# A change to a kernel

A Trainium2 kernel in Tile. Each change is traced through the code before it is run; then its result is given, and at the end why.

## The inputs

From the reference program:

~~~python
D_MODEL = 1024
BATCH = 1
SEQ = 256
DEPTH = 2
HEAD_DIM = 64
NSA_HEADS = 8
NSA_KV_HEADS = 2
NSA_GROUP = NSA_HEADS // NSA_KV_HEADS
MOBA_HEADS = 8
MIX_WIDTH = (NSA_HEADS + MOBA_HEADS) * HEAD_DIM
ROT_DIM = HEAD_DIM // 4
ROPE_THETA = 500000.0
CMP_LEN = 32
CMP_STRIDE = 16
CMP_HIDDEN = 256
SLC_BLOCK = 64
SLC_TOPN = 16
WINDOW = 512
MOBA_BLOCK = 256
MOBA_TOPK = 3
Q_BLOCK = 128
SLC_CHUNK = 128
MOBA_CHUNK = 32
D_FF = 2816
EPS = 1e-6
NEG = -1e30
FORCE_BONUS = 1e4
NSA_Q_COLS = NSA_HEADS * HEAD_DIM
NSA_KV_COLS = 3 * 2 * NSA_KV_HEADS * HEAD_DIM
NSA_GATE_COLS = NSA_HEADS * 3
MOBA_COLS = 3 * MOBA_HEADS * HEAD_DIM
IN_COLS = NSA_Q_COLS + NSA_KV_COLS + NSA_GATE_COLS + MOBA_COLS
RW_HEADS = 8
RW_HEAD_DIM = 64
RW_WIDTH = RW_HEADS * RW_HEAD_DIM
RW_DECAY_RANK = 64
RW_ICLR_RANK = 64
RW_GATE_RANK = 128
RW_COLS = 3 * RW_WIDTH + RW_DECAY_RANK + RW_ICLR_RANK + RW_GATE_RANK
RW_GN_EPS = 64e-5
RET_HEADS = 4
RET_QK_DIM = 64
RET_V_DIM = 128
RET_CHUNK = 128
def setup_inputs(seed=0):
    out = dict(first_inputs(seed))
    for name, value in second_inputs(seed + 1).items():
        if name != "x":
            out[name + "_2"] = value
    return out
def setup_inputs(seed=0):
    import zlib
    import numpy as np
    out = dict(_drawn_inputs(seed))
    spreads = {}
    factors = {'norm_ffn1': 3.579,
     'norm_mix': 4.318,
     'pos_ck': 8.0,
     'norm_ffn2': 4.128,
     'rw_w_up_2': 8.0,
     'rw_a0_2': 6.018,
     'rw_k_k_2': 4.867,
     'rw_k_a_2': 4.236,
     'rw_lnx_g_2': 5.402,
     'rw_lnx_b_2': 8.0,
     'sg_ln_g_2': 6.443,
     'sg_ln_b_2': 23.897,
     'ffn_conv_b_2': 4.942,
     'sg_b_2': 3.03}
    for name, (base, spread) in spreads.items():
        noise = np.random.default_rng([zlib.crc32(name.encode()), seed]).standard_normal(out[name].shape)
        drawn = base * np.exp(spread * noise) if base else spread * noise
        out[name] = __import__('jax').numpy.asarray(drawn.astype(out[name].dtype))
    for name, factor in factors.items():
        out[name] = (out[name] * factor).astype(out[name].dtype)
    return out
~~~

## The kernel

This version passes the check below. Parts that the changes do not touch are left out, as marked.

~~~python
import math
from contextlib import ExitStack
import numpy as np
import concourse.bass as bass
import concourse.tile as tile
from concourse import mybir
F32 = mybir.dt.float32
F32R = mybir.dt.float32r
BF16 = mybir.dt.bfloat16
U32 = mybir.dt.uint32
AF = mybir.ActivationFunctionType
ALU = mybir.AluOpType
AX = mybir.AxisListType
P = 128
D = 1024
S = 256
NT = 2
# ... lines 18 to 26 left out
def constants():
    f = np.float32
    c = {}
    i = np.arange(P)
    c["ident"] = np.eye(P)
    c["cmask"] = np.concatenate([np.zeros((P, P)), np.where(i[None, :] > i[:, None], NEG, 0.0)], 1)
    n = np.arange(16)
    t = np.arange(S).reshape(NT, P)
    ok = (16 * n[None, None] + 31 <= t[:, :, None]) & (n < 15)
    c["cneg"] = np.where(ok, 0.0, NEG).transpose(1, 0, 2).reshape(P, -1)
    c["c01"] = ok.astype(f).transpose(1, 0, 2).reshape(P, -1)
    c["bmask"] = (i[:, None] // 16 == np.arange(8)[None]).astype(f)
    def rope(inv):
        ang = np.arange(S, dtype=f)[:, None] * inv[None].astype(f)
        co, si = np.cos(ang), np.sin(ang)
        full = np.concatenate([co, co, -si, si], 1)
        return full.reshape(NT, P, -1).transpose(1, 0, 2).reshape(P, -1)
    c["rope1"] = rope(np.power(f(500000.0), -(np.arange(0, 16, 2, dtype=f) / f(16))))
    c["rope2"] = rope(f(1.0) / np.power(f(10000.0), np.linspace(0.0, 1.0, 32, dtype=f)))
    lg = np.log(1.0 - 2.0 ** (-5.0 - np.arange(4)))
    diff = i[None, :] - i[:, None]
    dec = np.where(diff[:, None] >= 0, np.exp(np.maximum(diff, 0)[:, None] * lg[None, :, None]), 0.0)
    c["rdec"] = (0.125 * dec).reshape(P, -1)
    c["rkdec"] = 0.125 * np.exp((127.0 - i)[:, None] * lg[None])
    qd = np.exp((i + 1.0)[None] * lg[:, None])
    c["rqdec"] = np.stack([np.repeat(qd[2 * a : 2 * a + 2], 64, axis=0) for a in range(2)], 1).reshape(P, -1)
    c["tri"] = -EM05 * ((i[:, None] <= i[None]).astype(f) - (i[:, None] <= 63))
    c["fcol"] = -EM05 * np.stack([i >= 64, i <= 63], 1)
    incl = (i[:, None] <= i[None]).astype(f)
# ... lines 56 to 61 stand in the diff
        o += v.shape[1]
        cols.append(v.astype(f))
    return np.ascontiguousarray(np.concatenate(cols, 1)), off
CST, COFF = constants()
UNIT = np.zeros((P, 16, 32), np.float32)
for _c in range(16):
    UNIT[:64, _c, _c] = 1.0
    UNIT[64:, _c, _c + 16] = 1.0
def lay_out(inputs):
    a = {k: np.asarray(v) for k, v in inputs.items()}
    out = {}
    out["cst"] = CST
    out["unit"] = UNIT.reshape(P, 512)
    out["x"] = a["x"].reshape(S, D)
    gs = [a[n][l].reshape(KD, P).T for n in NORMS for l in range(DEPTH)]
    out["gains"] = np.concatenate(gs, 1)
    out["pos"] = np.concatenate(
        [a[n][l].reshape(16, P).T for l in range(DEPTH) for n in ("pos_ck", "pos_cv")], 1
    )
    conv = np.concatenate([a["ffn_conv_w_2"], a["ffn_conv_b_2"][:, None]], 1)
# ... lines 82 to 84 left out
    out["rows"] = np.concatenate(
# ... lines 86 to 91 left out
    return {k: np.ascontiguousarray(v) for k, v in out.items()}
class Meter:
    def __init__(self):
        self.t = dict.fromkeys(("PE", "DVE", "ACT", "POOL", "SP"), 0.0)
        self.data, self.used, self.slot, self.cut, self.rings, self.last, self.func = {}, {}, {}, {}, {}, 0.0, None
# ... lines 97 to 101 left out
    def key(self, ap):
        name = ap.tensor.name
        div = self.cut.get(name)
        return name if div is None else (name, ap.offset // div % 2)
    def of(self, aps):
        return max((self.data.get(self.key(a), 0.0) for a in aps), default=0.0)
    def add(self, eng, op, args, kw):
        aps = [a for a in list(args) + list(kw.values()) if hasattr(a, "tensor") and hasattr(a, "free_size")]
        out = [a for a in (args[0] if args else kw.get("out"), kw.get("accum_out")) if a is not None]
        ins = [a for a in aps if all(a is not o for o in out)]
        start = max([self.t[eng]] + [self.data.get(self.key(a), 0.0) + 0.1 for a in ins]
                    + [self.slot.get(a.tensor.name, 0.0) for a in out])
        n = out[0].free_size()
        if op == "dma_start":
            self.t[eng] = start + (1.0 if eng == "POOL" else 0.05)
# ... lines 117 to 124 stand in the diff
                cost = (0.02 if op == "copy" else 0.06) + n * 0.00092
                func = args[2] if len(args) > 2 else None
                if func not in (None, AF.Copy, AF.Identity, AF.Square, self.func):
                    if (self.func, func) not in ((AF.Tanh, AF.Sigmoid), (AF.Sigmoid, AF.Tanh)):
                        cost += 1.3
                    self.func = func
            elif ALU.pow in args:
                cost = 0.3 + 0.16 * n
            else:
                cost = 0.04 + n * (0.0009 if op == "memset" else 0.0023)
            end = start + cost
            self.t[eng] = end
        for a in aps:
            name = a.tensor.name
            self.used[name] = max(self.used.get(name, 0.0), end)
        for a in out:
            k = self.key(a)
            self.data[k] = max(self.data.get(k, 0.0), end)
        if eng != "PE":
            self.last = max(self.last, end)
class Metered:
    def __init__(self, engine, name, meter):
        self.engine, self.name, self.meter = engine, name, meter
    def __getattr__(self, op):
        f = getattr(self.engine, op)
        def call(*args, **kw):
            self.meter.add(self.name, op, args, kw)
            return f(*args, **kw)
# ... lines 153 to 166 left out
NRAW, NSPLIT, AHEAD, PACE = 5, 6, 3, 1.0
class Builder:
    def __init__(self, tc, ctx, A, out):
        self.tc, self.A, self.out = tc, A, out
        self.meter = Meter()
        nc = self.nc = Engines(tc.nc, self.meter)
        self.cp = ctx.enter_context(tc.tile_pool(name="cp", bufs=1))
        self.wp = ctx.enter_context(tc.tile_pool(name="wp", bufs=NRAW))
        self.up = ctx.enter_context(tc.tile_pool(name="up", bufs=5))
# ... lines 176 to 182 left out
    def constants(self):
        nc, A = self.nc, self.A
# ... lines 185 to 187 left out
        self.ident = self.cp.tile([P, P], F32, name="ident")
# ... lines 189 to 192 left out
        for b in range(2):
            c = slice(b * 512, (b + 1) * 512)
            nc.sync.dma_start(self.x[0][:, c], A["x"][0:P, c])
            if b == 0:
                nc.scalar.dma_start(self.ident, A["cst"][:, 0:P])
                nc.scalar.dma_start(self.gains, A["gains"])
        nc.sync.dma_start(self.x[1], A["x"][P:2 * P])
        nc.vector.memset(self.mh, -0.5)
        nc.scalar.copy(self.small("warm", 8, 1), self.mh)
        nc.gpsimd.memset(self.dbd, 0.0)
        def rest():
            yield lambda: self.take_next >= 4
            nc.scalar.dma_start(self.cst, A["cst"][:, P:])
        self.begin(rest(), 0)
    def begin(self, gen, rank=0):
        self.tasks.append(Task(gen, rank))
        self.tasks.sort(key=lambda x: x.rank)
    def step(self, task):
        self.meter.last = self.meter.t["PE"]
# ... lines 212 to 216 left out
        if y is None:
            task.ready = self.meter.last + 0.1
        elif callable(y):
# ... lines 220 to 252 left out
    def c(self, name):
        o, n = COFF[name]
        return self.cst[:, o - P:o - P + n]
    def u(self, name, dt=F32, n=512):
        t = self.up.tile([P, n], dt, tag="u", bufs=NUNIT, name=name)
        return t
    def ps(self, name, tag="px"):
        bufs = 4 if tag == "px" else 2
        t = self.pp.tile([P, 512], F32, tag=tag, bufs=bufs, name=name)
        self.meter.new(t, tag, bufs)
        return t
    def small(self, name, n, bufs=4):
        return self.sp.tile([P, n], F32, tag=f"{name}", bufs=bufs, name=name)
    def bcast(self, ap, n):
        return bass.AP(tensor=ap.tensor, offset=ap.offset, ap=[[0, P], [1, n]])
    def row(self, l, name, n=512, o=0):
# ... lines 269 to 271 left out
    def fetch(self, freed, pace=BIG):
        nc = self.nc
        while True:
            did = False
            if self.dma_next < len(self.plan) and self.dma_next < self.split_next + NRAW:
                ap, k, n = self.plan[self.dma_next]
                raw = self.wp.tile([P, 1024], F32, tag="raw", bufs=NRAW, name="raw")
# ... lines 279 to 285 left out
            if (i < self.dma_next and i < self.take_next + AHEAD and i < freed + NSPLIT
                    and max(m["DVE"], m["ACT"]) < m["PE"] + pace):
                _, k, n = self.plan[i]
                m = k * n
                raw = self.raws.pop(i)
                h = self.wp.tile([P, 1024], F32R, tag="wh", bufs=NSPLIT, name="wh")
                lo = self.wp.tile([P, 1024], F32R, tag="wl", bufs=NSPLIT, name="wl")
# ... lines 293 to 312 left out
        per = max(1, 1024 // n)
# ... lines 314 to 326 left out
    def proj(self, xT, kn, n, evac, tag="ps", head=False):
        ps = [self.ps(f"pj{t}", tag) for t in range(NT)]
        per = max(1, 1024 // n)
        first = min(NSPLIT - 1, kn // per) if head else 1
# ... lines 331 to 333 left out
        while k0 < kn:
# ... lines 335 to 351 left out
            k0, first = k, 1
    def accum(self, hT, kn, after, scale=1.0, tail=NSPLIT - 1):
# ... lines 354 to 358 left out
                acc[t] = [self.ps(f"acc{t}{b}", ("ps", "pq")[t]) for b in range(2)]
# ... lines 360 to 395 left out
    def mean_sq(self, t):
        ss = self.small("ss", 2)
        for b in range(2):
            yield from self.have(t, b)
            self.nc.scalar.activation(self.u("junk", BF16), self.half(t, b), AF.Square, scale=1.0 / 32,
                                      accum_out=ss[:, b:b + 1])
        v, r = self.small("xv", 1), self.small("xr", 1, 6)
        self.nc.gpsimd.tensor_scalar(v, ss[:, 0:1], ss[:, 1:2], EPS, ALU.add, ALU.add)
# ... lines 404 to 412 left out
    def norm(self, t, gi, scaled=False):
        nc = self.nc
        F = "p (k f) -> p k f"
        diag = self.ident
        if scaled:
            r = yield from self.mean_sq(t)
            yield
            diag = self.u("diag", F32, P)
            nc.vector.tensor_scalar(diag, self.ident, r, None, ALU.mult)
            yield
        xg = []
        for i in range(2):
            yield from self.have(t, i)
            pt = self.ps("pt")
            for k in range(4):
                c = slice(k * P, (k + 1) * P)
                if scaled:
                    nc.tensor.matmul(pt[:, c], self.half(t, i)[:, c], diag, start=True, stop=True)
                else:
                    nc.tensor.transpose(pt[:, c], self.half(t, i)[:, c], diag)
            g = self.gains[:, gi * KD + i * 4:gi * KD + i * 4 + 4, None].to_broadcast([P, 4, P])
            xg.append(self.u("xg").rearrange(F, f=P))
            nc.vector.tensor_tensor(xg[i], pt.rearrange(F, f=P), g, ALU.mult)
            nc.scalar.copy(self.xh[:, i * 4:i * 4 + 4, t], xg[i])
        for i in range(2):
            c = slice(i * 4, i * 4 + 4)
            nc.vector.tensor_tensor(self.xl[:, c, t], xg[i], self.xh[:, c, t].bitcast(F32), ALU.subtract)
        self.ready_xT[t] = True
        if not scaled:
            yield
            self.rstd[t] = yield from self.mean_sq(t)
# ... lines 444 to 446 left out
    def turned(self, name, src, m=512):
        pt = self.ps("pt")
        for k in range(m // P):
            self.nc.tensor.transpose(pt[:, k * P:(k + 1) * P], src[:, k * P:(k + 1) * P], self.ident)
        h, lo = self.u(name + "h", F32R), self.u(name + "l", F32R)
        self.nc.scalar.copy(h[:, :m], pt[:, :m])
        yield
        self.nc.vector.tensor_tensor(lo[:, :m], pt[:, :m], h[:, :m].bitcast(F32), ALU.subtract)
        v = "p (k f) -> p k f"
        return h.rearrange(v, f=P), lo.rearrange(v, f=P)
# ... lines 457 to 461 left out
    def ffn(self, after):
        nc = self.nc
        hT = {}
        def turn(h, s, t, n):
            yield [h]
            hT[s // 512, t] = yield from self.turned("hT", h, n)
        for s in range(0, DFF, 512):
# ... lines 469 to 473 left out
            def up(t, p):
                h = self.u("h")
                nc.vector.scalar_tensor_tensor(h[:, :n], p[:, :n], self.rstd[t], sg[t][:, :n], ALU.mult, ALU.mult)
                self.begin(turn(h, s, t, n))
            self.proj(self.xT, KD, n, gate, "ps", s == 0)
            self.proj(self.xT, KD, n, up, "pq")
        def get(k, t):
            self.need(lambda: (k // 4, t) in hT)
            h, lo = hT[k // 4, t]
            return h[:, k % 4], lo[:, k % 4]
        self.accum(get, DFF // P, after, 0.5)
    def residual(self, t, b, acc, scale=1.0):
        xv = self.half(t, b)
        if scale == 1.0:
            self.nc.vector.tensor_tensor(xv, acc, xv, ALU.add)
        else:
            self.nc.vector.scalar_tensor_tensor(xv, acc, scale, xv, ALU.mult, ALU.add)
        self.halves[t] = b + 1
    def rope(self, v, t, name, nh, dim):
        nc = self.nc
        half = dim // 2
        r = self.c(name)[:, t * 2 * dim:(t + 1) * 2 * dim]
        def tab(o, n):
            return r[:, None, o:o + n].to_broadcast([P, nh, n])
        a = self.u("ropa")[:, :nh * dim].rearrange("p (h d) -> p h d", d=dim)
        b = self.u("ropb")[:, :nh * dim].rearrange("p (h d) -> p h d", d=dim)
        nc.vector.tensor_tensor(a, v[:, :, :dim], tab(0, dim), ALU.mult)
        nc.vector.tensor_tensor(b[:, :, :half], v[:, :, half:dim], tab(dim, half), ALU.mult)
        nc.vector.tensor_tensor(b[:, :, half:], v[:, :, :half], tab(dim + half, half), ALU.mult)
        nc.vector.tensor_tensor(v[:, :, :dim], a, b, ALU.add)
    def transpose4(self, name, src):
        pt = self.ps("pt")
        for k in range(4):
            self.nc.tensor.transpose(pt[:, k * P:(k + 1) * P], src[:, k * P:(k + 1) * P], self.ident)
# ... lines 508 to 542 stand in the diff
                    mn = self.small("mn", 2, 6)
                    for e in range(2):
                        c = slice(e * w, (e + 1) * w)
                        nc.vector.tensor_tensor_reduce(sm[:, c], ps[:, c], mask, op0=ALU.add, op1=ALU.min, scale=-0.125,
# ... lines 547 to 562 stand in the diff
            self.proj_plan(self.A["w_in"][l], 0, KD, c0, n)
        self.accum_plan(self.A["w_out"][l], 0, KD)
    def mixer1(self, l, after):
        nc, A = self.nc, self.A
        H64 = "p (h d) -> p h d"
        def group(name, n=512, m=None, then=None):
            r = []
            def evac(t, ps):
                r.append(self.u(name))
                nc.scalar.activation(r[t][:, :m or n], ps[:, :m or n], AF.Copy, scale=self.rstd[t])
                if then is not None:
# ... lines 574 to 597 stand in the diff
                yield [cds[t]]
# ... lines 599 to 675 stand in the diff
            self.rope(km[t].rearrange(H64, d=64), t, "rope1", 8, 16)
        qm = group("qm")
        for t in range(NT):
            self.rope(qm[t].rearrange(H64, d=64), t, "rope1", 8, 16)
        vm = group("vm")
        qmT, kmT = [], []
        def moba():
            yield lambda: (0, 1) in oT
            for t in range(NT):
# ... lines 685 to 719 stand in the diff
            h, lo = oT[k // 4, t]
# ... lines 721 to 728 stand in the diff
            self.wc.append(c)
    def compress(self, l, cT, kc_out, vc_out):
        nc, A = self.nc, self.A
        wk = self.u("wk")[:, :256].rearrange("p (a z d) -> p a z d", a=2, z=2)
        wv = self.u("wv")[:, :128].rearrange("p (a d) -> p a d", a=2)
# ... lines 734 to 761 stand in the diff
        for a in range(2):
            nc.tensor.matmul(pk[:, 0:32], wk[:, a].rearrange("p z d -> p (z d)"), hid[0][:, a], start=a == 0, stop=a == 1)
        for a in range(2):
            nc.tensor.matmul(pk[:, 64:128], hid[1][:, a], wv[:, a], start=a == 0, stop=a == 1)
        kc = self.u("kc")[:, :64].rearrange("p (g z n) -> p g z n", g=2, z=2)
        nc.gpsimd.memset(kc, 0.0)
        for z in range(2):
            nc.vector.tensor_copy(kc[z * 64:(z + 1) * 64, :, z], pk[z * 64:(z + 1) * 64, 0:32].rearrange("p (g n) -> p g n", g=2))
        vc = self.u("vc")
        nc.vector.tensor_tensor(vc.rearrange("p (h d) -> p h d", d=64), pk[:, None, 64:128].to_broadcast([P, 8, 64]),
                                self.c("bmask")[:, :, None].to_broadcast([P, 8, 64]), ALU.mult)
# ... lines 773 to 782 stand in the diff
                nc.tensor.matmul(sc[:, p * 32:(p + 1) * 32], qT[t][:, p], kc[0][:, p // 2].rearrange("p z n -> p (z n)"),
                                 start=True, stop=True)
            s = self.u("cs")[:, :P].rearrange(HN, n=16)
            neg = self.c("cneg")[:, None, t * 16:(t + 1) * 16].to_broadcast([P, 8, 16])
            one = self.c("c01")[:, None, t * 16:(t + 1) * 16].to_broadcast([P, 8, 16])
            nc.vector.scalar_tensor_tensor(s, sc[:, :P].rearrange(HN, n=16), 0.125, neg, ALU.mult, ALU.add)
            m = self.small("cm", 16, 2)
            nc.vector.tensor_reduce(m[:, :8], s, AX.X, ALU.max)
            nc.vector.tensor_tensor(s, s, m[:, :8, None].to_broadcast([P, 8, 16]), ALU.subtract)
            e = self.u("ce")
            ev = e[:, :P].rearrange(HN, n=16)
            nc.scalar.activation(ev, s, AF.Exp)
            nc.vector.tensor_tensor(ev, ev, one, ALU.mult)
            nc.vector.tensor_reduce(m[:, 8:16], ev, AX.X, ALU.add)
# ... lines 797 to 804 stand in the diff
            pt = self.ps("pt")
            nc.tensor.transpose(pt[:, :P], es[t][:, :P], self.ident)
            eT = self.u("eT")
            nc.scalar.copy(eT[:, :P], pt[:, :P])
# ... lines 809 to 818 stand in the diff
        yield
        for b in range(2):
            xv = self.half(t, b)
            self.nc.vector.scalar_tensor_tensor(xv, xv, r, g[b], ALU.mult, ALU.mult)
    def gain_row(self, name):
        g = [self.u("grow") for _ in range(2)]
        for b in range(2):
            self.nc.sync.dma_start(g[b], self.bcast(self.A[name][b * 512:(b + 1) * 512], 512))
        return g
    def conv_plan(self, l):
        w = self.A["ffn_w_up_2"][l]
        for f0 in range(0, DFF // P, 2):
# ... lines 831 to 833 left out
        self.accum_plan(self.A["ffn_w_down_2"][l], 0, DFF // P)
    def conv_ffn(self, l, after):
        nc, A = self.nc, self.A
        cv = self.u("conv")[:, :176].rearrange("p (k j) -> p k j", j=4)
        nc.sync.dma_start(cv, A["conv"][l].rearrange("p (k j) -> p k j", j=4))
        nk = DFF // P
        hT = {}
        for f0 in range(0, nk, 2):
            tags = ("ps", "pq") if f0 % 4 else ("px", "px")
            ps = {(half, f): self.ps("cf", tags[half]) for half in range(2) for f in range(2)}
            for k0 in (0, 4):
                for half in range(2):
# ... lines 846 to 848 left out
                    for f in range(2):
                        c = slice(f * P, (f + 1) * P)
                        for k in range(4):
                            self.mm3(ps[half, f][:, :S], wh[:, k, c], wl[:, k, c],
# ... lines 853 to 857 left out
            for f in range(2):
                self.begin(self.conv_gate(f0 + f, [ps[half, f] for half in range(2)], cv, hT))
        def get(k, t):
            self.need(lambda: k in hT)
            return [hT[k][:, o + t * P:o + (t + 1) * P] for o in (0, S)]
        self.accum(get, nk, after)
    def conv_gate(self, k, ps, cv, hT):
        nc = self.nc
        cs = self.u("cs")
        for half in range(2):
            pr = cv[:, half * (DFF // P) + k]
            o, c = ps[half][:, :S], cs[:, half * S:(half + 1) * S]
            nc.scalar.activation(c, o, AF.Identity, scale=pr[:, 2:3], bias=pr[:, 3:4])
        yield
        for half in range(2):
            pr = cv[:, half * (DFF // P) + k]
            o, c = ps[half][:, :S], cs[:, half * S:(half + 1) * S]
            nc.vector.scalar_tensor_tensor(c[:, 1:], o[:, :-1], pr[:, 1:2], c[:, 1:], ALU.mult, ALU.add)
            nc.vector.scalar_tensor_tensor(c[:, 2:], o[:, :-2], pr[:, 0:1], c[:, 2:], ALU.mult, ALU.add)
        yield
        nc.scalar.activation(cs[:, :S], cs[:, :S], AF.Silu)
        yield
        nc.vector.tensor_tensor(cs[:, :S], cs[:, :S], cs[:, S:], ALU.mult)
        h = self.u("h", F32R)
        nc.scalar.copy(h[:, :S], cs[:, :S])
        yield
        nc.vector.tensor_tensor(h[:, S:], cs[:, :S], h[:, :S].bitcast(F32), ALU.subtract)
        hT[k] = h
    def scaled(self, name, ps, t, n=512, func=AF.Copy):
# ... lines 887 to 889 left out
    def mixer2_plan(self, l):
        w_in, w_b = self.A["w_in_2"][l], self.A["w_branch_2"][l]
        def cols(c0, n=512):
            self.proj_plan(w_in, 0, KD, c0, n)
        def branch(b):
            for hf in range(2):
                self.proj_plan(w_b[b], 0, 4, hf * 512, 512)
# ... lines 897 to 903 left out
        self.accum_plan(self.A["w_out_2"][l], 0, KD)
    def shifted_mix(self, l, st, name, c0, n, eng):
# ... lines 906 to 916 left out
        def mix():
            for t in range(NT):
                yield [prev[t]]
                eng.tensor_tensor(prev[t][:, :n], prev[t][:, :n], p[t][:, :n], ALU.subtract)
                eng.tensor_tensor(prev[t][:, :n], prev[t][:, :n], mu[:, :n], ALU.mult)
                eng.tensor_tensor(p[t][:, :n], p[t][:, :n], prev[t][:, :n], ALU.add)
            yield
            st[name] = p
        self.begin(mix(), 0)
    def mixer2(self, l, after):
        nc, A = self.nc, self.A
# ... lines 928 to 941 left out
        def group(name, func=AF.Copy):
            r = []
            self.proj(self.xT, KD, 512, lambda t, ps: r.append(self.scaled(name, ps, t, 512, func)))
            return r
# ... lines 946 to 952 left out
        def branch(b, hf):
            def get(kk, t):
                self.need(lambda: (b, t) in yT)
                h, lo = yT[b, t]
# ... lines 957 to 965 left out
        GT = {}
# ... lines 967 to 977 left out
        def get(kk, t):
            self.need(lambda: (kk // 4, t) in GT)
            h, lo = GT[kk // 4, t]
            return h[:, kk % 4], lo[:, kk % 4]
        self.accum(get, KD, after, 1.0, 4)
    def retention(self, qk, rv, rg, done):
        nc = self.nc
        F = "p (k f) -> p k f"
# ... lines 986 to 988 left out
        kd = self.u("kd")
# ... lines 990 to 1004 left out
        qs = self.u("qs")[:, :256].rearrange(F, f=P)
        nc.vector.tensor_tensor(qs, qkT[1][:, 0:2], self.c("rqdec").rearrange(F, f=P), ALU.mult)
        yield
        for t in range(NT):
# ... lines 1009 to 1022 left out
            for par in range(2):
                p = self.ps("py")
# ... lines 1025 to 1032 left out
                for j in range(2):
                    h = 2 * j + par
                    nc.scalar.activation(y[:, h * P:(h + 1) * P], p[:, j * P:(j + 1) * P], AF.Square,
                                         accum_out=ss[:, h:h + 1])
# ... lines 1037 to 1045 left out
    def gating(self, l, su, sv, done):
        nc, A = self.nc, self.A
# ... lines 1048 to 1080 left out
    def rw_init(self, l, st):
        nc, A = self.nc, self.A
# ... lines 1083 to 1095 left out
    def rw_ranks(self, l, st):
# ... lines 1097 to 1101 left out
        for t in range(NT):
            pt = self.ps("pt")
# ... lines 1104 to 1144 left out
        st.update(a=a, g=g, fs=fs, pin=pin, pinv=pinv, pex=pex)
# ... lines 1146 to 1152 left out
    def rw_keys(self, l, st):
# ... lines 1154 to 1178 left out
        kr, BT, KT, Kh = [], [], [], []
# ... lines 1180 to 1186 left out
        for t in range(NT):
            BT.append(self.transpose4("BT", bh[t]))
            x = self.up.tile([P, 4, 2, P], F32, tag="kr", name="kr")
            kr.append(x)
            pt = self.ps("pt")
# ... lines 1192 to 1195 left out
        F = "p (k f) -> p k f"
# ... lines 1197 to 1203 left out
        for t in range(NT):
            for par in range(2):
# ... lines 1206 to 1211 left out
                pv = pL.rearrange(F, f=P)
# ... lines 1213 to 1222 left out
        Lc = self.up.tile([P, 32, 32], F32, tag="kr", name="Lc")
        src = sysd.rearrange("b y s t -> (b y) s t")
        for hf in range(2):
            nc.sync.dma_start(Lc[hf * 64:hf * 64 + 64], src)
        nc.gpsimd.memset(Lc.rearrange("p s t -> p (s t)")[:, 0::33], 1.0)
        T = self.u("T").rearrange("p (c t) -> p c t", c=16)
        nc.sync.dma_start(T, self.A["unit"].rearrange("p (c t) -> p c t", c=16))
        st.update(kr=kr, BT=BT, Bh=bh, off=off, Lc=Lc, T=T)
        for t in range(NT):
            sq, kh = self.u("sq"), self.u("kh")
# ... lines 1233 to 1240 left out
        st.update(KT=KT, Kh=Kh)
    def rw_queries(self, l, st):
# ... lines 1243 to 1245 left out
        r, pin, kr = st["r"], st["pin"], st["kr"]
# ... lines 1247 to 1250 left out
        for t in range(NT):
            pt = self.ps("pt")
# ... lines 1253 to 1269 left out
    def rw_products(self, l, st):
# ... lines 1271 to 1273 left out
        kr, BT, KT, v, mrb = (st[n] for n in ("kr", "BT", "KT", "v", "m"))
# ... lines 1275 to 1296 left out
        st.update(mrb=mrb, X=X, Y=Y)
    def rw_chain(self, l, st, done):
# ... lines 1299 to 1303 left out
        kr, off, T, Lc = (st[n] for n in ("kr", "off", "T", "Lc"))
        lnx = self.row(l, "lnx_g"), self.row(l, "lnx_b")
        tmp = self.u("Tt")
# ... lines 1307 to 1330 left out
        for t in range(NT):
# ... lines 1332 to 1349 left out
            if t == 0:
# ... lines 1351 to 1358 left out
                pv = pN.rearrange("p (j f) -> p j f", f=P)
# ... lines 1360 to 1400 left out
def phase_list():
    ph = []
# ... lines 1403 to 1409 left out
def emit(tc, A, out, upto=None):
# ... lines 1411 to 1465 left out
def kernel(**inputs):
# ... lines 1467 to 1470 left out
    A = {
# ... lines 1472 to 1478 left out
~~~

## The check

Each version is built for the chip and then run in the instruction-level simulator with its race detector on. The run must end, and the outputs must be finite and agree with the reference within bounds. A version can fail by a data race, a semaphore race, a deadlock, NaN or inf, wrong values, a read of memory that it has not written, or a refusal by the build. The simulator fills memory that was never written with NaN and refuses most reads of bytes that still belong to an earlier tile. Tile gives a tile its slot at its first write; tiles of one tag take their slots in the order in which the code first writes them, while other ready work may be reordered; a deadlock over slots is found when the kernel is built.

## Change 1, to the kernel above

~~~diff
--- before.py
+++ after.py
@@ -56,6 +56,8 @@
     strict = (i[:, None] < i[None]).astype(f)
     c["mk3"] = np.concatenate([incl, strict, incl], 1)
     c["moff"] = strict * (i[:, None] // 32 < i[None] // 32)
+    j = np.arange(64)
+    c["pair"] = (i[:, None] // 64 == j[None] // 32) & (i[:, None] % 32 == j[None] % 32)
     off, cols, o = {}, [], 0
     for k, v in c.items():
         off[k] = (o, v.shape[1])
@@ -117,8 +119,14 @@
             end = start + n * out[0].partition_size() * 4e-6 / 0.35 + 2.0
         else:
             if eng == "PE":
-                f = 2 if op == "transpose" else 4 if args[2].dtype == F32 else 1
-                cost = f * max(n, args[1].free_size() if f == 4 else 0) / 2400 + 0.003
+                m = args[1].free_size()
+                if op == "transpose":
+                    cost = n / 1200
+                elif args[2].dtype == F32:
+                    cost = max(n, m) / 600 * (1.0 if m > 64 else 0.6 if m > 32 else 0.3)
+                else:
+                    cost = max(n, 2 * m) / 2400
+                cost += 0.003
             elif eng == "DVE":
                 cost = 0.07 + max(a.free_size() for a in aps) / 960
             elif eng == "ACT":
@@ -508,35 +516,40 @@
         o = self.u(name)
         self.nc.scalar.copy(o, pt)
         return o.rearrange("p (k f) -> p k f", f=P)
-    def attend(self, jobs):
+    def attend(self, jobs, place, factor, fresh):
         nc = self.nc
         sms, pes, ptss = {}, {}, {}
-        for i in range(len(jobs) + 3):
-            if i >= 3:
-                t, units = jobs[i - 3]
-                for pts, (_, v, pv, _) in zip(ptss.pop(i - 3), units):
-                    out = pv()
-                    for e in range(2):
-                        for kb in range(t + 1):
-                            k = e * (t + 1) + kb
-                            nc.tensor.matmul(out[e], pts[:, k * P:(k + 1) * P], v(e, kb), start=kb == 0, stop=kb == t)
+        for i in range(len(jobs) + 4):
+            if i >= 4:
+                t, j, units = jobs[i - 4]
+                n = t + 1
+                pts = ptss.pop(i - 4)
+                for e in range(2):
+                    for kb in range(n):
+                        for u in range(2):
+                            k = e * n + kb
+                            nc.tensor.matmul(place(t, j, u, e), units[u][1](e, kb), pts[u][:, k * P:(k + 1) * P],
+                                             start=fresh and kb == 0, stop=kb == n - 1 and (fresh or e == 1),
+                                             skip_group_check=True)
             if 1 <= i <= len(jobs):
-                t, units = jobs[i - 1]
+                t, j, units = jobs[i - 1]
                 w = P * (t + 1)
                 pes[i - 1] = []
-                for (sm, mn), (_, _, _, sums) in zip(sms.pop(i - 1), units):
+                sums = self.small("sums", 4)
+                for u, (sm, mn) in enumerate(sms.pop(i - 1)):
                     pe = self.u("pe")
                     for e in range(2):
                         c = slice(e * w, (e + 1) * w)
                         nc.scalar.activation(pe[:, c], sm[:, c], AF.Exp, scale=-1.0, bias=mn[:, e:e + 1],
-                                             accum_out=sums()[e])
+                                             accum_out=sums[:, 2 * u + e:2 * u + e + 1])
                     pes[i - 1].append(pe)
+                pes[i - 1].append(sums)
             if i < len(jobs):
-                t, units = jobs[i]
+                t, j, units = jobs[i]
                 w = P * (t + 1)
                 mask = self.c("cmask")[:, 256 - w:256]
                 sms[i] = []
-                for score, _, _, _ in units:
+                for score, _ in units:
                     ps = self.ps("sc")
                     score(ps, w)
                     sm = self.u("sm")
@@ -547,16 +560,25 @@
                                                        scalar=BIG, accum_out=mn[:, e:e + 1])
                     sms[i].append((sm, mn))
             if 2 <= i <= len(jobs) + 1:
-                t, units = jobs[i - 2]
-                ptss[i - 2] = []
-                for pe in pes.pop(i - 2):
+                t, j, units = jobs[i - 2]
+                w = P * (t + 1)
+                *pe2, sums = pes[i - 2]
+                r = self.small("rsum", 4)
+                factor(t, j, r, sums)
+                for u, pe in enumerate(pe2):
+                    v = pe[:, :2 * w].rearrange("p (e f) -> p e f", e=2)
+                    nc.vector.tensor_tensor(v, v, r[:, 2 * u:2 * u + 2, None].to_broadcast([P, 2, w]), ALU.mult)
+            if 3 <= i <= len(jobs) + 2:
+                t, j, units = jobs[i - 3]
+                ptss[i - 3] = []
+                for pe in pes.pop(i - 3)[:2]:
                     n = 2 * (t + 1)
                     pt = self.ps("pt")
                     for k in range(n):
                         nc.tensor.transpose(pt[:, k * P:(k + 1) * P], pe[:, k * P:(k + 1) * P], self.ident)
                     pts = self.u("pts")
                     nc.scalar.copy(pts[:, :n * P], pt[:, :n * P])
-                    ptss[i - 2].append(pts)
+                    ptss[i - 3].append(pts)
             yield
     def mixer1_plan(self, l):
         for c0, n in ((512, 512), (1024, 280), (0, 512), (1816, 512), (1304, 512), (2328, 512)):
@@ -574,24 +596,24 @@
                     then(t, ps, r[t])
             self.proj(self.xT, KD, n, evac, "ps", name == "kv1")
             return r
-        cT = [self.up.tile([P, 3, S], F32, tag="kr", name="cT") for i in range(2)]
+        cT = [self.u("cT").rearrange("p (j g n) -> p j g n", j=16, g=2) for i in range(2)]
+        pos = self.small("pos", 32, 2)
+        nc.gpsimd.dma_start(pos, A["pos"][:, l * 32:(l + 1) * 32])
         for i in range(2):
-            nc.gpsimd.memset(cT[i], 0.0)
-            o = (l * 2 + i) * 16
-            pv = cT[i][:, 2, 0:32].rearrange("p (j z) -> p j z", z=2)[:, :, 0]
-            nc.gpsimd.dma_start(pv, A["pos"][:, o:o + 16])
-        cds, kds, gt = [], [], []
-        def twice(t, ps, kv):
-            cd = self.u("cd").rearrange("p (a z d) -> p a z d", z=2, d=64)
-            nc.gpsimd.tensor_copy(cd, kv[:, 0:256].rearrange(H64, d=64)[:, :, None, :].to_broadcast([P, 4, 2, 64]))
-            cds.append(cd)
+            nc.gpsimd.memset(cT[i][:, 8:16, :, 15:16], 0.0)
+        gt = []
         def gates(t, ps, kv):
             g = self.small("gate", 24, 2)
             nc.scalar.activation(g, ps[:, 256:280], AF.Sigmoid, scale=self.rstd[t])
             gt.append(g.rearrange("p (h c) -> p h c", c=3))
-        kv1 = group("kv1", then=twice)
-        kT, qT, qrT, kc, vc = [], [], [], [], []
-        o_nsa = [self.u("onsa") for t in range(NT)]
+        cds, kds = [], []
+        def twice(o, src, n):
+            nc.gpsimd.tensor_copy(o, src.rearrange(H64, d=64)[:, :, None, :].to_broadcast([P, n, 2, 64]))
+        def doubled(t, ps, kv):
+            cds.append(self.u("cd").rearrange("p (a z d) -> p a z d", z=2, d=64))
+            twice(cds[t], kv[:, 0:256], 4)
+        kv1 = group("kv1", then=doubled)
+        kc, vc, qT, kh, kl, qst = [], [], [], [], [], {}
         oT = {}
         def keys():
             for t in range(NT):
@@ -599,77 +621,102 @@
                 pt = self.ps("pt")
                 for k in range(4):
                     nc.tensor.transpose(pt[:, k * P:(k + 1) * P], cds[t][:, k].rearrange("p z d -> p (z d)"), self.ident)
-                pv = pt.rearrange("p (i g f) -> p i g f", i=2, g=2)
+                pv = pt.rearrange("p (i g n j z) -> p i z j g n", i=2, g=2, n=8, z=2)
                 for i in range(2):
-                    nc.scalar.copy(cT[i][0:64, 0:2, t * P:(t + 1) * P], pv[0:64, i])
-                    if t == 0:
-                        nc.scalar.copy(cT[i][64:128, 0:2, 0:P - 1], pv[64:128, i, :, 1:])
-                    else:
-                        nc.scalar.copy(cT[i][64:128, 0:2, P - 1:2 * P - 1], pv[64:128, i])
+                    for z in range(2):
+                        r = slice(z * 64, (z + 1) * 64)
+                        for hf in range(2):
+                            n0 = 1 if hf and t == 0 else 0
+                            o = cT[i][r, hf * 8:hf * 8 + 8, :, 8 * t + n0 - hf:8 * t + 8 - hf]
+                            at = pos[r, i * 16 + hf * 8:i * 16 + hf * 8 + 8, None, None].to_broadcast([64, 8, 2, 8 - n0])
+                            nc.vector.tensor_tensor(o, pv[r, i, z, :, :, n0:], at, ALU.add)
                 yield
             yield from self.compress(l, cT, kc, vc)
         self.begin(keys())
         kv2 = group("kv2", 280, 256, gates)
         for t in range(NT):
-            kd = self.u("kd").rearrange("p (a z d) -> p a z d", z=2, d=64)
-            for i, src in ((0, kv1[t][:, 256:384]), (1, kv2[t][:, 0:128])):
+            kds.append(self.u("kd").rearrange("p (a z d) -> p a z d", z=2, d=64))
+            for e, src in enumerate((kv1[t][:, 256:384], kv2[t][:, 0:128])):
                 self.rope(src.rearrange(H64, d=64), t, "rope1", 2, 16)
-                nc.gpsimd.tensor_copy(kd[:, 2 * i:2 * i + 2],
-                                      src.rearrange(H64, d=64)[:, :, None, :].to_broadcast([P, 2, 2, 64]))
-            kds.append(kd)
+                twice(kds[t][:, 2 * e:2 * e + 2], src, 2)
         qs = group("qn")
         def vs(e, kb, g):
             return kv1[kb][:, 384 + g * 64:448 + g * 64] if e == 0 else kv2[kb][:, 128 + g * 64:192 + g * 64]
+        def stacked(t, hf):
+            qi = self.u("qi", F32R).rearrange("p (h z d) -> p h z d", z=2, d=64)
+            q = qs[t][:, hf * 256:(hf + 1) * 256].rearrange(H64, d=64)
+            nc.scalar.copy(qi[:, :, 0], q)
+            yield
+            nc.vector.tensor_tensor(qi[:, :, 1], q, qi[:, :, 0].bitcast(F32), ALU.subtract)
+            yield
+            pt = self.ps("pt")
+            for h in range(4):
+                nc.tensor.transpose(pt[:, h * P:(h + 1) * P], qi[:, h].rearrange("p z d -> p (z d)").bitcast(F32),
+                                    self.ident)
+            o = self.u("qst", F32R)
+            nc.scalar.copy(o, pt)
+            qst[t, hf] = o.rearrange("p (h f) -> p h f", f=P)
+        def split_oT(b, t, p):
+            h, lo = self.u("oTh", F32R), self.u("oTl", F32R)
+            nc.scalar.copy(h, p)
+            yield
+            nc.vector.tensor_tensor(lo, p, h.bitcast(F32), ALU.subtract)
+            v = "p (k f) -> p k f"
+            oT[b, t] = h.rearrange(v, f=P), lo.rearrange(v, f=P)
         def nsa():
             yield lambda: vc
+            for g in range(2):
+                kh.append(self.u("kh", F32R).rearrange("p (e k f) -> p e k f", e=2, k=2))
+                kl.append(self.u("kl", F32R).rearrange("p (e k f) -> p e k f", e=2, k=2))
             for t in range(NT):
-                kT.append(self.transpose4("kT", kds[t].rearrange("p a z d -> p (a z d)")))
+                pt = self.ps("pt")
+                for k in range(4):
+                    nc.tensor.transpose(pt[:, k * P:(k + 1) * P], kds[t][:, k].rearrange("p z d -> p (z d)"), self.ident)
+                pv = pt.rearrange("p (e g f) -> p g e f", g=2, e=2)
+                for g in range(2):
+                    nc.scalar.copy(kh[g][:, :, t], pv[:, g])
                 qT.append(self.transpose4("qT", qs[t]))
                 self.rope(qs[t].rearrange(H64, d=64), t, "rope1", 8, 16)
+                for g in range(2):
+                    nc.vector.tensor_tensor(kl[g][:, :, t], pv[:, g], kh[g][:, :, t].bitcast(F32), ALU.subtract)
                 yield
             for t in range(NT):
-                qrT.append(self.transpose4("qrT", qs[t]))
-            yield
-            sums = [self.small("sums", 16) for t in range(NT)]
-            pvs = {}
-            def pv_of(t):
-                if t not in pvs:
-                    pvs[t] = [self.ps("pv", "pq") for _ in range(2)]
-                return pvs[t]
+                for hf in range(2):
+                    yield from stacked(t, hf)
+            yield
+            out = {}
+            def out_of(t):
+                if t not in out:
+                    out[t] = self.ps("pv", "pq")
+                return out[t]
             def unit(t, h):
-                g, b = h // 4, 64 * (h % 2)
+                g = h // 4
                 def score(ps, w):
-                    for kb in range(t + 1):
-                        nc.tensor.matmul(ps[:, :2 * w].rearrange("p (e f) -> p e f", e=2)[:, :, kb * P:(kb + 1) * P],
-                                         qrT[t][b:b + 64, h // 2], kT[kb][b:b + 64, g::2], start=True, stop=True)
-                return (score, lambda e, kb: vs(e, kb, g), lambda: [x[:, h * 64:(h + 1) * 64] for x in pv_of(t)],
-                        lambda: [sums[t][:, e * 8 + h:e * 8 + h + 1] for e in range(2)])
-            jobs = [(t, [unit(t, 2 * j), unit(t, 2 * j + 1)]) for t in range(NT) for j in range(4)]
-            cmp = self.compressed(qT, kc, vc, gt, o_nsa)
+                    q = qst[t, g][:, h % 4]
+                    nc.tensor.matmul(ps[:, :2 * w], q, kh[g][:, :, 0:t + 1], start=True, stop=False)
+                    nc.tensor.matmul(ps[:, :2 * w], q, kl[g][:, :, 0:t + 1], start=False, stop=True)
+                return score, lambda e, kb: vs(e, kb, g)
+            def factor(t, j, r, sums):
+                nc.vector.reciprocal(r, sums)
+                r2 = r.rearrange("p (u e) -> p u e", e=2)
+                nc.vector.tensor_tensor(r2, r2, gt[t][:, 2 * j:2 * j + 2, 1:3], ALU.mult)
+            jobs = [(t, j, [unit(t, 2 * j), unit(t, 2 * j + 1)]) for t in range(NT) for j in range(4)]
+            cmp = self.compressed(qT, kc, vc, gt, out_of)
             n = 0
-            for y in self.attend(jobs):
+            def place(t, j, u, e):
+                return out_of(t)[64 * u:64 * u + 64, j * P:(j + 1) * P]
+            for y in self.attend(jobs, place, factor, False):
                 yield y
                 n += 1
-                if n in (2, 3, 4):
+                if n in (1, 2):
                     for z in cmp:
                         yield z
                         break
-                for t, at in ((0, 7), (1, 11)):
+                if n == 3:
+                    yield from cmp
+                for t, at in ((0, 8), (1, 12)):
                     if n == at:
-                        for z in cmp:
-                            yield z
-                        r = self.small("rsum", 16, 2)
-                        nc.vector.reciprocal(r, sums[t])
-                        for e in range(2):
-                            re = r[:, e * 8:(e + 1) * 8]
-                            nc.vector.tensor_tensor(re, re, gt[t][:, :, e + 1], ALU.mult)
-                            tmp = self.u("tmp")
-                            nc.vector.tensor_tensor(tmp.rearrange(H64, d=64), pvs[t][e].rearrange(H64, d=64),
-                                                    re[:, :, None].to_broadcast([P, 8, 64]), ALU.mult)
-                            nc.gpsimd.tensor_tensor(o_nsa[t], o_nsa[t], tmp, ALU.add)
-            yield
-            for t in range(NT):
-                oT[0, t] = yield from self.turned("oT", o_nsa[t])
+                        self.begin(split_oT(0, t, out[t]), 0)
         self.begin(nsa())
         km = group("km")
         for t in range(NT):
@@ -685,35 +732,29 @@
                 kmT.append(self.transpose4("kmT", km[t]))
                 qmT.append(self.transpose4("qmT", qm[t]))
                 yield
-            sums = [self.small("sums", 16) for t in range(NT)]
-            pvs = {}
-            def pv_of(t):
-                if t not in pvs:
-                    pvs[t] = self.ps("pv", "px")
-                return pvs[t]
-            def unit(t, j, par):
-                hs = [4 * j + par, 4 * j + 2 + par]
-                b = 64 * par
+            out = {}
+            def place(t, j, u, e):
+                if t not in out:
+                    out[t] = self.ps("pv", "px")
+                return out[t][64 * u:64 * u + 64, (2 * j + e) * P:(2 * j + e + 1) * P]
+            def unit(t, j, u):
                 def score(ps, w):
-                    for e, h in enumerate(hs):
+                    b = slice(64 * u, 64 * u + 64)
+                    for e in range(2):
                         for kb in range(t + 1):
-                            nc.tensor.matmul(ps[:, e * w + kb * P:e * w + (kb + 1) * P], qmT[t][b:b + 64, h // 2],
-                                             kmT[kb][b:b + 64, h // 2], start=True, stop=True)
-                return (score, lambda e, kb: vm[kb][:, hs[e] * 64:(hs[e] + 1) * 64],
-                        lambda: [pv_of(t)[:, h * 64:(h + 1) * 64] for h in hs], lambda: [sums[t][:, h:h + 1] for h in hs])
+                            nc.tensor.matmul(ps[:, e * w + kb * P:e * w + (kb + 1) * P], qmT[t][b, 2 * j + e],
+                                             kmT[kb][b, 2 * j + e], start=True, stop=True)
+                return score, lambda e, kb: vm[kb][:, (4 * j + 2 * e + u) * 64:(4 * j + 2 * e + u + 1) * 64]
+            def factor(t, j, r, sums):
+                nc.vector.reciprocal(r, sums)
             n = 0
-            for y in self.attend([(t, [unit(t, j, 0), unit(t, j, 1)]) for t in range(NT) for j in range(2)]):
+            for y in self.attend([(t, j, [unit(t, j, u) for u in range(2)]) for t in range(NT) for j in range(2)],
+                                 place, factor, True):
                 yield y
                 n += 1
-                for t, at in ((0, 5), (1, 7)):
+                for t, at in ((0, 6), (1, 8)):
                     if n == at:
-                        r = self.small("rsum", 16, 2)
-                        nc.vector.reciprocal(r[:, :8], sums[t][:, :8])
-                        om = self.u("om")
-                        nc.vector.tensor_tensor(om.rearrange(H64, d=64), pvs[t].rearrange(H64, d=64),
-                                                r[:, :8, None].to_broadcast([P, 8, 64]), ALU.mult)
-                        yield
-                        oT[1, t] = yield from self.turned("oT", om)
+                        self.begin(split_oT(1, t, out[t]), 0)
         self.begin(moba())
         def get(k, t):
             self.need(lambda: (k // 4, t) in oT)
@@ -721,8 +762,8 @@
             return h[:, k % 4], lo[:, k % 4]
         self.accum(get, KD, after, 1.0, 4)
     def load_wc(self, l):
-        i, q = divmod(len(self.wc), 4)
-        if i < 2:
+        q, i = divmod(len(self.wc), 2)
+        if q < 4:
             c = self.up.tile([P, 4, 256], F32, tag="kr", name="wc")
             w = self.A[("w_ck1", "w_cv1")[i]][l, q * 512:(q + 1) * 512]
             self.nc.sync.dma_start(c, w.rearrange("(k p) f -> p k f", p=P))
@@ -734,28 +775,33 @@
         for z in range(2):
             nc.gpsimd.dma_start(wk[:, :, z], A["w_ck2"][l].rearrange("(a p) d -> p a d", p=P))
         nc.gpsimd.dma_start(wv, A["w_cv2"][l].rearrange("(a p) d -> p a d", p=P))
-        hid, loads = [], self.wc
-        for i in range(2):
-            ph = self.ps("ph")
-            for q in range(4):
-                raw = loads[i * 4 + q]
-                yield [raw]
+        loads = self.wc
+        ph = self.ps("ph")
+        for q in range(4):
+            yield [loads[2 * q], loads[2 * q + 1]]
+            for k in (0, 2):
+                for i in range(2):
+                    for r in range(2):
+                        jj = q * 4 + k + r
+                        c = 32 * (2 * i + r)
+                        nc.tensor.matmul(ph[c:c + 32, :256], cT[i][:, jj].rearrange("p g n -> p (g n)"),
+                                         loads[2 * q + i][:, k + r], start=jj < 2, stop=jj >= 14, skip_group_check=True)
+                if k == 0:
+                    yield
+            for _ in range(2):
                 self.load_wc(l)
-                for k in range(4):
-                    jj = q * 4 + k
-                    rhs = cT[i][:, :, 2 * jj:2 * jj + 225:16]
-                    for hh in range(2):
-                        nc.tensor.matmul(ph[:, hh * 48:hh * 48 + 45], raw[:, k, hh * P:(hh + 1) * P], rhs,
-                                         start=jj == 0 and hh == 0, stop=jj == 15, skip_group_check=True)
-            bias = self.small("cbias", 2)
-            phv = ph[:, :96].rearrange("p (a f) -> p a f", a=2)[:, :, :45].rearrange("p a (g n) -> p a g n", g=3)
-            nc.vector.tensor_copy(bias, phv[:, :, 2, 0])
-            nrep = 1 if i == 0 else 4
-            hk = self.u("hk")[:, :2 * 2 * nrep * 16].rearrange("p (a g r n) -> p a g r n", a=2, g=2, r=nrep)
-            nc.gpsimd.memset(hk, 0.0)
+        hs = self.u("hs")
+        nc.scalar.copy(hs[:, :256], ph[:, :256])
+        yield
+        pt = self.ps("pt")
+        for a in range(2):
+            nc.tensor.matmul(pt[:, a * 64:(a + 1) * 64], hs[:, a * P:(a + 1) * P], self.c("pair"), start=True, stop=True)
+        pv = pt[:, :P].rearrange("p (a i g n) -> p a i g n", a=2, i=2, g=2)
+        hid = []
+        for i, nrep in ((0, 1), (1, 4)):
+            hk = self.u("hk")[:, :64 * nrep].rearrange("p (a g r n) -> p a g r n", a=2, g=2, r=nrep)
             for a in range(2):
-                src = phv[:, a, 0:2, None, :].to_broadcast([P, 2, nrep, 15])
-                nc.scalar.activation(hk[:, a, :, :, 0:15], src, AF.Gelu_apprx_tanh, bias=bias[:, a:a + 1])
+                nc.scalar.activation(hk[:, a], pv[:, a, i, :, None].to_broadcast([P, 2, nrep, 16]), AF.Gelu_apprx_tanh)
             hid.append(hk.rearrange("p a g r n -> p a (g r n)"))
         yield
         pk = self.ps("pk")
@@ -773,10 +819,10 @@
         kc_out.append(kc)
         vc_out.append(vc)
         yield
-    def compressed(self, qT, kc, vc, gt, o_nsa):
+    def compressed(self, qT, kc, vc, gt, out_of):
         nc = self.nc
         HN = "p (h n) -> p h n"
-        es, ms = [], []
+        es = []
         for t in range(NT):
             sc = self.ps("sc")
             for p in range(4):
@@ -797,8 +843,8 @@
             nc.vector.tensor_scalar_max(m[:, 8:16], m[:, 8:16], 1.0)
             nc.vector.reciprocal(m[:, 0:8], m[:, 8:16])
             nc.vector.tensor_tensor(m[:, 0:8], m[:, 0:8], gt[t][:, :, 0], ALU.mult)
+            nc.vector.tensor_tensor(ev, ev, m[:, 0:8, None].to_broadcast([P, 8, 16]), ALU.mult)
             es.append(e)
-            ms.append(m)
         yield
         eTs = []
         for t in range(NT):
@@ -809,10 +855,10 @@
             eTs.append(eT)
         yield
         for t in range(NT):
-            po = self.ps("po")
-            nc.tensor.matmul(po, eTs[t][:, :P], vc[0], start=True, stop=True)
-            nc.vector.tensor_tensor(o_nsa[t].rearrange("p (h d) -> p h d", d=64), po.rearrange("p (h d) -> p h d", d=64),
-                                    ms[t][:, 0:8, None].to_broadcast([P, 8, 64]), ALU.mult)
+            for j in range(4):
+                c = slice(j * P, (j + 1) * P)
+                nc.tensor.matmul(out_of(t)[:, c], vc[0][:, c], eTs[t][:, :P], start=j == 0, stop=False,
+                                 skip_group_check=True)
         yield
     def row_norm(self, t, g):
         r = yield from self.mean_sq(t)
~~~

### Trace

1. The hunks in order.
 - `constants`: new column block `pair` [128, 64] at the end of `CST`.
 - `Meter`: new cost formulas; emits no instruction.
 - `attend`: takes `place, factor, fresh`, gains one stage, normalises `pe` before the transpose, and writes PV transposed at 64-partition halves.
 - `mixer1` head: `cT` moves from tag `kr` to `u`; new `pos` tile; `cd`/`kd` filled by `twice`.
 - `keys`, `nsa`: pos added on DVE; `kh`, `kl`, `qst` in F32R; one `pq` bank per `t`; `split_oT`.
 - `moba`: same `place` scheme in `px`.
 - `load_wc`, `compress`: k and v weights interleaved; one `ph` bank in four partition strips; fold by `pair`.
 - `compressed`: gates folded into `ev`; output matmuls go into `out_of(t)`.

2. `pair`. Its entry is true where `i // 64 == j // 32` and `i % 32 == j % 32`. Partition 32·(2i+r)+gn therefore maps to column 32i+gn, summing r=0 and r=1. `cols.append(v.astype(f))` turns bool into float, and `off[k]` records 64 columns. The loading slice `A["cst"][:, P:]` is open-ended, so it covers the new block; the line that sizes `self.cst` is left out.

3. `cT` coverage. The view is [128, 16 j, 2 g, 16 n]. Source time is 16n+2j+z. For t=0, hf=0 windows 0..7 are written; for hf=1, `n0 = 1` writes windows 0..6. For t=1, hf=0 writes 8..15 and hf=1 writes 7..14. Only hf=1 at n=15 is missing, and `memset(cT[i][:, 8:16, :, 15:16], 0.0)` writes exactly that. Both z halves are written, because each transposed block carries d twice. No NaN remains.

4. Operands of that add. Output and `pos` share start partition 0 or 64, and `pv` is the sole PSUM input, which the Trainium skill's PSUM page permits. The shape [64, 8, 2, 8-n0] has three free dims on all three operands. `pos[r, i*16+jj]` holds row 2jj+z of the position table at partition 64z+d, matching `a[n][l].reshape(16, P).T`. The `l*32` offset agrees with the old `(l * 2 + i) * 16`.

5. `compress`. Output `ph[c:c + 32, :256]` has c=32·(2i+r), with jj=q·4+k+r, so r is the parity of jj. `start=jj < 2` fires once per strip: jj=0 for c=0 and 64, jj=1 for c=32 and 96. Does one strip's start wipe another? The PSUM page states that the clear covers the bank times the quadrants written, and each strip is one quadrant. jj=14 and 15 stop the groups. All 128 partitions of 256 columns are written before `scalar.copy(hs[:, :256], ph[:, :256])`.

6. Fold and hidden layer. `hs[:, a*P:...]` against `pair` gives [128 hidden, (i g n)] in `pt` columns a·64. `hk` has 64·nrep columns and the Gelu writes all 16 windows, so the removed memset of `hk` left nothing unwritten. Window 15 is finite and later killed: `c01` is zero where n is 15, and `ev` is multiplied by it.

7. Weight loads. `q, i = divmod(len(self.wc), 2)` gives k0, v0, k1, v1..., agreeing with `loads[2 * q + i]`. The first trip needs two entries already present, and each trip calls `load_wc` twice. The initial count is in lines left out; the move of `cT` out of `kr` only frees slots there.

8. `compressed` into `out_of(t)`. j=0 has `start=True` over 128 partitions, clearing the whole bank; j=1..3 find clear bits and overwrite. Does attention PV, `start` false, come later? `cmp` is stepped at n=1 and n=2 and exhausted by `yield from cmp` at n=3, after trip i=2. The first PV is at trip i=4. It accumulates on set bits in both quadrant pairs. `break` leaves the generator alive since `cmp` holds it.

9. `attend` indices. Job i: score at i, exp at i+1, scaling at i+2, transposes at i+3, PV at i+4. `pes[i - 2]` is read without popping, then `pes.pop(i - 3)[:2]` drops `sums`. `sums` columns 2u+e match `r[:, 2u:2u+2]`. For NSA, `gt[t][:, 2j:2j+2, 1:3]` is head 2j+u and gate 1+e, as the old `gt[t][:, :, e + 1]` was. With t=1 the final PV uses k=3 of `pts`, column 384..511.

10. MoBA with `fresh`. For e=0, t=1: u=0 kb=0 start (quadrants 0-1), u=1 kb=0 start (quadrants 2-3), then both accumulate kb=1. Does e=1's start destroy e=0? It clears bits, not data, and e=0 is finished. Head 4j+2e+u lands in block 2j+e, half u, which is the layout `get` consumes.

11. NSA scores. `qi` stacks high and low q; `kh`, `kl` carry the same key rows in both halves, since `twice` duplicates d. The sum (qh+ql)·kh + (qh+ql)·kl is complete. `a = 2e+g`, and `"p (e g f) -> p g e f"` matches. `kh[g][:, :, 0:t+1]` is 2w columns, at most 512, one bank. At t=0 only slot 0 is read. Both operands are F32R, and their producers write F32R tiles.

12. `split_oT` timing. NSA t=0 PV ends at i=7, n=8; t=1 at i=11, n=12. MoBA gives n=6 and n=8, the latter the last of 8 trips. Each bank is complete when its split begins. ACT and DVE reads of one bank are ordered by the framework's bank dependencies.

13. Slots. `pq` holds exactly two output banks, released by the splits before `accum` can consume `oT[0, 1]`. Tag `u` gains `cT`, `kl`, `qst` and one more pair of `pe`, and loses `onsa`, `tmp`, `kT`, `qrT`. `NUNIT` is left out, so the margin cannot be formed; this stays a residual deadlock risk rather than a finding.

14. Weighing. No printed line leads to a fault. The riskiest new access is the gate-scaled compressed result sharing an accumulation bank with both attention branches; `yield from cmp` at n=3, with `start=j == 0` alone clearing bits, closes it. The remaining doubt is `u` occupancy. The forecast is a pass.

Verdict before the run: it passes the check (chance of passing: 71 in 100).

### Result

The version passed the check.

## Why change 1 passed

A near version failed with a data race:

~~~text
PsumBankConflict: PSUM bank conflict (core 0): PE WRITE(sc_2850) and the earlier PE WRITE(sc_2850) both use PSUM bank 4, partitions 0-31, and nothing orders them: the earlier instruction is PE instruction #1466 and engine PE is only synchronized with PE instructions through #1445. PSUM collision: two Tensor Engine matmuls from different row tiles (stationary operands at SBUF partitions 0 and 64, tiling mode 64x128) write the same PSUM bank quadrant (partitions 0-127 and 0-127) without ordering. The PE array runs different row tiles of one tiling mode concurrently; on trn2 this is NRT error 1004 (PSUM_COLLISION) at 4 or more fp32 columns per matmul and silently wrong sums at 1-2 columns.
[cut]
~~~

From that version to this one (the hunks that bear on the fault; 3 others are left out):

~~~diff
--- before.py
+++ after.py
@@ -739,20 +734,20 @@
                 yield
             out = {}
-            def place(t, j, x):
+            def place(t, j, u, e):
                 if t not in out:
                     out[t] = self.ps("pv", "px")
-                return out[t][64 * x:64 * x + 64, j * P:(j + 1) * P]
-            def unit(t, j):
+                return out[t][64 * u:64 * u + 64, (2 * j + e) * P:(2 * j + e + 1) * P]
+            def unit(t, j, u):
                 def score(ps, w):
+                    b = slice(64 * u, 64 * u + 64)
                     for e in range(2):
-                        b = 64 * e
                         for kb in range(t + 1):
-                            nc.tensor.matmul(ps[:, e * w + kb * P:e * w + (kb + 1) * P], qmT[t][b:b + 64, j],
-                                             kmT[kb][b:b + 64, j], start=True, stop=True)
-                return score, lambda e, kb: vm[kb][:, (2 * j + e) * 64:(2 * j + e + 1) * 64]
+                            nc.tensor.matmul(ps[:, e * w + kb * P:e * w + (kb + 1) * P], qmT[t][b, 2 * j + e],
+                                             kmT[kb][b, 2 * j + e], start=True, stop=True)
+                return score, lambda e, kb: vm[kb][:, (4 * j + 2 * e + u) * 64:(4 * j + 2 * e + u + 1) * 64]
             def factor(t, j, r, sums):
                 nc.vector.reciprocal(r, sums)
             n = 0
-            for y in self.attend([(t, j, [unit(t, 2 * j), unit(t, 2 * j + 1)]) for t in range(NT) for j in range(2)],
+            for y in self.attend([(t, j, [unit(t, j, u) for u in range(2)]) for t in range(NT) for j in range(2)],
                                  place, factor, True):
                 yield y
~~~

The easiest place to break was the MoBA score in `attend`. Its heads sit in two 64-partition halves of `qmT` and `kmT`, so a score contracts over K=64 from SBUF partition 0 or 64, which are different row tiles.

The passing version fixes the half per unit: `b = slice(64 * u, 64 * u + 64)`, with `e` choosing only the block `2 * j + e`. Each unit draws its own `ps = self.ps("sc")`, so every matmul into one `sc` bank comes from one row tile.

The near version had `b = 64 * e` inside the `e` loop. One `sc` bank then took matmuls from partitions 0 and 64 with only queue order between them. Its message names this: "stationary operands at SBUF partitions 0 and 64, tiling mode 64x128", both writes to `sc_2850`. The deciding rule is in the message and in the Trainium skill's PSUM page: different row tiles may not access one bank at the same time.

`place`, the head index 4j+2e+u and the v slice moved with it, so head and output column still agree. PV and NSA scores contract over all 128 partitions; only PV's output is split, into two 64-partition halves.

On a chip. No chip run of this version is shown, and a pass in the simulator leaves that open.

The trace in hindsight. The forecast was right, but no step tested row tiles. Step 10 checked MoBA's clear bits and head order, and step 11 only the NSA scores; the MoBA score's `qmT[t][b, 2 * j + e]` was never traced, so the risk that sank the near version was left open. Step 14's "riskiest new access" names the shared `out_of(t)` bank, a real accumulation concern, yet not the recorded failure. Step 13's list for tag `u` is incomplete: `kh`, `qi` and `hs` also join it, and `om` leaves it. Steps 2, 7 and 13 rested on left-out lines (the size of `self.cst`, the initial weight loads, `NUNIT`); the pass settles those for the build and the simulator.

To carry over. When matmuls with K=64 operands at SBUF partitions 0 and 64 are regrouped, check that all those of one tiling mode writing the same PSUM bank quadrant start at the same partition or are ordered by a wait or an explicit drain, since TensorE queue order does not separate different row tiles of one tiling mode there.
